# A change to a kernel

A Trainium2 kernel in raw Bass. Each change is traced through the code before it is run; then its result is given, and at the end why.

## The inputs

From the reference program:

~~~python
D_MODEL = 1024
BATCH = 1
SEQ = 2048
DEPTH = 2
N_META = 16
N_MIXERS = 2
N_CONV_LAYERS = (DEPTH + 1) // 2
N_GLA_LAYERS = DEPTH // 2
DN_ALPHA = (2 * DEPTH) ** 0.25
DN_BETA = (8 * DEPTH) ** -0.25
LN_EPS = 1e-5
RMS_EPS = 1e-6
CONV_CH = D_MODEL
CONV_TAPS = 31
CONV_IN = 3 * CONV_CH
GLA_HEADS = 4
GLA_DK = D_MODEL // 2
GLA_DV = D_MODEL
GLA_HK = GLA_DK // GLA_HEADS
GLA_HV = GLA_DV // GLA_HEADS
GLA_GATE_RANK = 16
GLA_TAU = 16.0
GLA_CHUNK = 64
GLA_IN = 2 * GLA_DK + 2 * GLA_DV + GLA_GATE_RANK
DEPTH_2 = 1
D_MIX = D_MODEL
D_ATTN = D_MIX // 2
D_POOL = D_MIX - D_ATTN
HEAD_DIM = 64
N_Q_HEADS = D_ATTN // HEAD_DIM
N_KV_HEADS = 2
Q_PER_KV = N_Q_HEADS // N_KV_HEADS
D_KV = N_KV_HEADS * HEAD_DIM
WINDOW = 128
BLOCK = 128
N_BUCKETS = 32
MAX_DISTANCE = 128
POOL_WINDOWS = (2, 4, 8, 16)
N_POOL_GROUPS = len(POOL_WINDOWS)
POOL_GROUP = D_POOL // N_POOL_GROUPS
D_IN = 2 * D_ATTN + 2 * D_KV + 2 * D_POOL
EPS = 1e-6
NEG = -1e30
_drawn_inputs = setup_inputs
def setup_inputs(seed=0):
    out = dict(first_inputs(seed))
    for name, value in second_inputs(seed + 1).items():
        if name != "x":
            out[name + "_2"] = value
    return out
def setup_inputs(seed=0):
    import zlib
    import numpy as np
    out = dict(_drawn_inputs(seed))
    spreads = {}
    factors = {'conv_b_in': 8.0,
     'conv_b_dw': 8.0,
     'conv_norm_g': 8.0,
     'conv_norm_b': 8.0,
     'conv_b_out': 2.975,
     'gla_b_a': 8.0,
     'gla_norm_g': 8.0,
     'attn_sink_2': 8.0}
    for name, (base, spread) in spreads.items():
        noise = np.random.default_rng([zlib.crc32(name.encode()), seed]).standard_normal(out[name].shape)
        drawn = base * np.exp(spread * noise) if base else spread * noise
        out[name] = __import__('jax').numpy.asarray(drawn.astype(out[name].dtype))
    for name, factor in factors.items():
        out[name] = (out[name] * factor).astype(out[name].dtype)
    return out
~~~

## The kernel

This version passes the check below. Parts that the changes do not touch are left out, as marked.

~~~python
from contextlib import ExitStack
import numpy as np
import concourse.bass as bass
from concourse import mybir
F32 = mybir.dt.float32
F16 = mybir.dt.float16
ACT = mybir.ActivationFunctionType
ALU = mybir.AluOpType
P = 128
D = 1024
KT = D // P
SEQ = 2048
META = 16
L = META + SEQ
# ... lines 15 to 18 left out
TAPS = 31
HALO = TAPS - 1
WS = 256.0
TW = [416, 416, 416, 408, 408]
TO = [sum(TW[:t]) for t in range(len(TW))]
NTT = len(TW)
PRM_TAP, PRM_BDW, PRM_BA, PRM_BG, PRM_BZ, PRM_NG, PRM_NB = 0, 31, 32, 33, 34, 35, 36
NPRM = 37
# ... lines 27 to 34 left out
    def sb(self, name, shape, dt=F32):
        return self.ctx.enter_context(self.nc.sbuf_tensor(f"{self.stage}_{name}", shape, dt))
# ... lines 37 to 41 left out
class Ahead:
    def __init__(self, nc):
        self.nc, self.sem, self.count = nc, nc.alloc_semaphore(name="loaded_ahead"), 0
        self.half = nc.alloc_semaphore(name="half_loaded_ahead")
# ... lines 46 to 51 left out
    return w_out.rearrange("(k p) n -> p k n", p=P)
def three_pass(nc, out, w_hi, w_lo, x_hi, x_lo, first, last):
    nc.tensor.matmul(out, w_hi, x_hi, start=first, stop=False)
    nc.tensor.matmul(out, w_hi, x_lo, start=False, stop=False)
    return nc.tensor.matmul(out, w_lo, x_hi, start=False, stop=last)
def conv_mix(nc, ahead, next_w, xT, conv_w, conv_prm, gate_z, H_hi, H_lo, C):
    with ExitStack() as ctx:
        m = Mem(nc, ctx, "cm")
        G, A, Z = 0, 1, 2
        LAG = 2
        NW = KT * P
# ... lines 63 to 69 stand in the diff
        w_z = [m.sb("w_z_hi", [P, 3, KT, P], F16), m.sb("w_z_lo", [P, 3, KT, P], F16)]
        prm = m.sb("prm", [P, KT * NPRM])
# ... lines 72 to 78 stand in the diff
        pj = [m.ps(f"proj{b}", [P, 512]) for b in range(4)]
        s_x = [m.sem(f"x_loaded{t}") for t in range(NTT)]
        s_xh, s_xl = m.sem("x_hi_done"), m.sem("x_lo_done")
        s_w = [m.sem("w_loaded0"), m.sem("w_loaded1")]
        s_ws, s_wh = m.sem("w_scaled"), m.sem("w_hi_done")
        s_wl, s_wlp = m.sem("w_lo_done"), m.sem("w_lo_done_pool")
        s_prm, s_ps = m.sem("prm_loaded"), m.sem("prm_scaled")
        s_mm = [m.sem("gate_psum"), m.sem("a_psum"), m.sem("z_psum")]
        s_th, s_sig, s_glu, s_sz = m.sem("tanh_done"), m.sem("sig_done"), m.sem("glu_done"), m.sem("siluz_done")
        s_read = [s_th, s_glu, s_sz]
        s_szo = [m.sem("siluz_stored0"), m.sem("siluz_stored1")]
        s_halo, s_first, s_fp, s_fs = m.sem("halo_zero"), m.sem("first_kept"), m.sem("first_products"), m.sem("first_sums")
        s_init, s_tap = m.sem("tap_sum_started"), m.sem("tap_added")
        s_base, s_ring, s_add = m.sem("c_started"), m.sem("product_done"), m.sem("product_added")
        s_end = m.sem("last_tile_done")
        sections = []
        for j in range(KT + LAG):
            for t in range(NTT):
                sections += [(j, t, G), (j, t, A)] if j < KT else []
                sections += [(j - LAG, t, Z)] if j >= LAG else []
        def bank(j, t, s):
            return pj[sections.index((j, t, s)) % 4][:, 0:TW[t]]
        def weights(h, j, s):
            return w_z[h][:, j % 3] if s == Z else w_ga[h][:, j % 2, s]
        def rows(ap):
            return ap.rearrange("p k n -> p (k n)")
        def wait_split(eng, i):
            if i < 3:
                eng.wait_ge(s_wl, i + 1)
            else:
# ... lines 109 to 120 stand in the diff
                def load_w(i):
                    if i >= 2:
                        wait_split(sp, i - 2)
                    sp.dma_start(ws[:, i % 2, :], conv_w[i]).then_inc(s_w[i % 2], 16)
                def load_x(t):
                    sp.dma_start(xs[:, :, TO[t]:TO[t] + TW[t]],
                                 xT.rearrange("(k p) n -> p k n", p=P)[:, :, TO[t]:TO[t] + TW[t]]).then_inc(s_x[t], 16)
                load_w(0)
                load_x(0)
                sp.dma_start(prm[:, :], conv_prm).then_inc(s_prm, 16)
                load_w(1)
                for t in range(1, NTT):
                    load_x(t)
                for j in range(KT + LAG):
# ... lines 135 to 138 left out
                    if j >= LAG:
                        for t in range(NTT):
                            sp.wait_ge(s_sz, (j - LAG) * NTT + t + 1)
                            sp.dma_start(gate_z[j - LAG][:, TO[t]:TO[t] + TW[t]], sz[:, t % 2, 0:TW[t]]).then_inc(s_szo[t % 2], 16)
                sp.wait_ge(s_mm[Z], KT * NTT)
                sp.dma_start(w_out_room(H_hi)[:, :, 0:512], w_out_rows(next_w)[:, :, 0:512]).then_inc(ahead.half, 16)
# ... lines 145 to 148 left out
            def _(act):
                nc.scalar.preload_act_table_set("silu_and_others")
                def split_w(j, s):
                    i = 3 * j + s
                    act.wait_ge(s_w[i % 2], 16 * (i // 2 + 1))
                    old = j - (3 if s == Z else 2)
                    if old >= 0:
                        act.wait_ge(s_mm[s], (old + 1) * NTT)
                    nc.scalar.activation(ws[:, i % 2, :], ws[:, i % 2, :], ACT.Copy, scale=WS).then_inc(s_ws, 1)
                    act.wait_ge(s_ws, i + 1)
                    nc.scalar.activation(rows(weights(0, j, s)), ws[:, i % 2, :], ACT.Copy).then_inc(s_wh, 1)
                def split_x(t):
                    act.wait_ge(s_x[t], 16)
                    nc.scalar.activation(H_hi[:, :, TO[t]:TO[t] + TW[t]], xs[:, :, TO[t]:TO[t] + TW[t]],
                                         ACT.Copy).then_inc(s_xh, 1)
                def gate(j, t):
                    i, w = j * NTT + t, TW[t]
                    act.wait_ge(s_mm[G], i + 1)
                    if i >= 2:
                        act.wait_ge(s_glu, i - 1)
                    nc.scalar.activation(sig[:, i % 2, 0:w], bank(j, t, G), ACT.Tanh, scale=0.5 / WS,
                                         bias=col(j, PRM_BG)).then_inc(s_th, 1)
                    act.wait_ge(s_th, i + 1)
                    nc.scalar.activation(sig[:, i % 2, 0:w], sig[:, i % 2, 0:w], ACT.Copy, scale=0.5, bias=0.5).then_inc(s_sig, 1)
                def silu_z(j, t):
                    act.wait_ge(s_mm[Z], j * NTT + t + 1)
                    stored = j * (3, 2)[t % 2] + t // 2
                    if stored:
# ... lines 177 to 202 stand in the diff
                pv = prm[:, :].rearrange("p (j n) -> p j n", n=NPRM)
                nc.scalar.activation(pv[:, :, 0:TAPS], pv[:, :, 0:TAPS], ACT.Copy, scale=1.0 / WS).then_inc(s_ps, 1)
                nc.scalar.activation(pv[:, :, PRM_BA:PRM_BA + 1], pv[:, :, PRM_BA:PRM_BA + 1], ACT.Copy,
                                     scale=WS).then_inc(s_ps, 1)
                nc.scalar.activation(pv[:, :, PRM_BG:PRM_BG + 1], pv[:, :, PRM_BG:PRM_BG + 1], ACT.Copy,
# ... lines 208 to 263 stand in the diff
                    if t == 0:
                        wait_split(pe, 3 * j + s)
                    if j == 0 and s == G:
                        pe.wait_ge(s_xl, t + 1)
                    if n >= 4:
                        oj, ot, os = sections[n - 4]
                        pe.wait_ge(s_read[os], oj * NTT + ot + 1)
                    hi, lo = weights(0, j, s), weights(1, j, s)
                    for k in range(KT):
                        mm = three_pass(nc, bank(j, t, s), hi[:, k, :], lo[:, k, :], H_hi[:, k, TO[t]:TO[t] + TW[t]],
                                        H_lo[:, k, TO[t]:TO[t] + TW[t]], k == 0, k == KT - 1)
                    mm.then_inc(s_mm[s], 1)
            @block.vector
            def _(dve):
                def split_w(j, s):
                    i = 3 * j + s
                    dve.wait_ge(s_wh, i + 1)
                    nc.vector.tensor_tensor(rows(weights(1, j, s)), ws[:, i % 2, :], rows(weights(0, j, s)),
                                            ALU.subtract).then_inc(s_wl, 1)
                def split_x(t):
                    dve.wait_ge(s_xh, t + 1)
                    nc.vector.scalar_tensor_tensor(out=H_lo[:, :, TO[t]:TO[t] + TW[t]], in0=xs[:, :, TO[t]:TO[t] + TW[t]], scalar=1.0,
                                                   in1=H_hi[:, :, TO[t]:TO[t] + TW[t]], op0=ALU.mult,
                                                   op1=ALU.subtract).then_inc(s_xl, 1)
                def gated(j, t):
                    i, w = j * NTT + t, TW[t]
# ... lines 290 to 353 stand in the diff
        self.fixed = isinstance(T, int)
        self.s = 4 * T + (u + 1)
        self.r = (u + 1) % 4
        self.half = 2 * T + (u + 1) // 2
        self.quarter = T + (u + 1) // 4
        self.n = META if self.fixed and self.s == 0 else P
        self.first = 0 if self.fixed and self.s == 0 else self.s * P + (META - P)
    def plus(self, d):
        return Row(self.T + (self.u + d) // 4, (self.u + d) % 4)
    def ok(self):
        return not self.fixed or 0 <= self.s <= LAST
    def of(self, dram):
        return dram[self.first:self.first + self.n, :] if self.fixed else dram[bass.ds(self.first, self.n), :]
NS = 1 + SEQ // P
LAST = NS - 1
GROUP = 4 * P
# ... lines 370 to 378 left out
def group_cols(T):
    return (0, META) if isinstance(T, int) and T < 0 else (T * GROUP + META, GROUP)
def span(ap, start, n):
    return ap[:, start:start + n] if isinstance(start, int) else ap[:, bass.ds(start, n)]
# ... lines 383 to 387 left out
def group_f32(M, k, T, start=None):
    c0, w = group_cols(T)
    start = c0 if start is None else start
    return span(M, start + k * L, w)
def group_split(M, k, T, first=0, n=None, start=None):
# ... lines 393 to 396 left out
    return span(M16, (start + k * L) * 2 + first, n), span(M16, (start + k * L) * 2 + (w + first), n)
def row_cols(H, row, h, first=None):
    first = row.first if first is None else first
    if row.fixed:
        return H[:, 4 * h:4 * h + 4, first:first + row.n]
    return H[:, 4 * h:4 * h + 4, bass.ds(first, row.n)]
def conv_out(nc, ahead, next_loads, rows_in, vecs, rows_out, norm_prm, gate_z, M, H_hi, H_lo):
    g_dram, b_dram, bias_dram = vecs
    with ExitStack() as ctx:
        m = Mem(nc, ctx, "co")
        R = 3
        GROUPS = ((0, META + 2 * P), (META + 2 * P, 2 * P)) + tuple((META + g * GROUP, GROUP) for g in range(1, SEQ // GROUP))
# ... lines 409 to 412 left out
        UNITS = {0: (1, range(KT))}
        UNITS.update({4 * T + u - 7: (T, range(2 * u, 2 * u + 2)) for T in (2, 3, 4) for u in range(4)})
# ... lines 415 to 429 left out
        sz = m.sb("silu_z", [P, R, GROUP])
# ... lines 431 to 457 left out
        def n_of(s):
            return META if s == 0 else P
        def first_of(s):
            return 0 if s == 0 else META + (s - 1) * P
# ... lines 462 to 465 left out
        def c_tile(T, k):
            return M[:, k * L + GROUPS[T][0]:k * L + sum(GROUPS[T])]
        def c_half(T, k, lo, first=0, n=None):
            c0, w = GROUPS[T]
            first += 2 * (k * L + c0) + lo * w
            return M16[:, first:first + (w if n is None else n)]
        def units(eng, s):
            T, ks = UNITS.get(s, (0, ()))
# ... lines 474 to 480 left out
        with nc.Block() as block:
            @block.sync
            def _(sp):
# ... lines 484 to 498 left out
                def vector(buf, v, sem):
                    sp.dma_start(buf[:, :], bass.AP(v.tensor, v.offset, [[0, P], [1, D]])).then_inc(sem, 16)
# ... lines 501 to 526 left out
            def _(pool):
# ... lines 528 to 532 left out
                def add_bias(s):
# ... lines 534 to 536 left out
                    nc.gpsimd.tensor_tensor(tile(s), tile(s), bias_bc[0:n_of(s), :], ALU.add).then_inc(s_xb, 1)
                def gate(T, k):
                    n, w = T * KT + k, GROUPS[T][1]
                    pool.wait_ge(c_sl, n + 1)
                    pool.wait_ge(c_sz[n % R], 16 * (n // R) + 16)
                    nc.gpsimd.tensor_tensor(sl[:, n % R, 0:w], sl[:, n % R, 0:w], sz[:, n % R, 0:w], ALU.mult).then_inc(c_m, 1)
# ... lines 543 to 546 left out
                def gated(T, ks):
                    for i, k in enumerate(ks):
                        gate(T, k)
                        if i:
                            low(T, ks[i - 1])
                    if len(ks):
                        low(T, ks[-1])
                def scale_shift(s):
# ... lines 555 to 559 left out
                    nc.gpsimd.tensor_tensor(tile(s), tile(s), b_bc[0:n_of(s), :], ALU.add).then_inc(s_h, 1)
                gated(0, range(KT))
                add_bias(0)
                for s in range(NS):
                    gated(*UNITS.get(s, (0, ())))
# ... lines 565 to 569 left out
            def _(act):
                nc.scalar.preload_act_table_set("sqrt_and_others")
                act.wait_ge(s_eps, 2)
                def square(T, k):
# ... lines 574 to 577 left out
                    nc.scalar.activation(sq[:, k % 2, 0:GROUPS[T][1]], c_tile(T, k), ACT.Square).then_inc(c_sq, 1)
                def mean_square(T):
# ... lines 580 to 582 left out
                    nc.scalar.activation(spread_of(T), spread_of(T), ACT.Sqrt, bias=eps[:, 1:2]).then_inc(c_sd, 1)
                def silu(T, k):
# ... lines 585 to 590 left out
                    nc.scalar.activation(sl[:, n % R, 0:w], c_tile(T, k), ACT.Silu, scale=prm[:, 2 * k:2 * k + 1],
                                         bias=prm[:, 2 * k + 1:2 * k + 2]).then_inc(c_sl, 1)
                def high(T, k):
                    n, w = T * KT + k, GROUPS[T][1]
                    act.wait_ge(c_m, n + 1)
                    nc.scalar.activation(c_half(T, k, 0), sl[:, n % R, 0:w], ACT.Copy).then_inc(c_hi, 1)
                def gated(T, ks, beside=None):
                    for i, k in enumerate(ks):
                        if i == 0:
                            silu(T, k)
                        if i + 1 < len(ks):
                            silu(T, ks[i + 1])
                        high(T, k)
                        if beside:
                            beside(k)
# ... lines 606 to 614 left out
                nc.scalar.activation(bias_bc[:, :], bias_bc[:, :], ACT.Copy, scale=1.0 / ALPHA).then_inc(s_bias, 1)
                gated(0, range(KT), next_squares)
                mean_square(1)
                for s in range(NS + 2):
                    gated(*UNITS.get(s, (0, ())))
# ... lines 620 to 622 left out
                    if s >= 2:
                        n, first = n_of(s - 2), first_of(s - 2)
                        for h in range(2):
                            act.wait_ge(s_tr, 2 * (s - 2) + h + 1)
                            nc.scalar.activation(H_hi[:, 4 * h:4 * h + 4, first:first + n],
                                                 pt[h][:, :].rearrange("p (k n) -> p k n", k=4)[:, :, 0:n], ACT.Copy).then_inc(s_th, 1)
                    if s < NS:
                        n, b = n_of(s), s % 2
                        act.wait_ge(s_mv, s + 1)
                        nc.scalar.activation(sd[0:n, b, 0:1], mv[0:n, b, 1:2], ACT.Sqrt, bias=eps[0:n, 0:1]).then_inc(s_sd, 1)
                        act.wait_ge(s_nm, s + 1)
                        nc.scalar.activation(tile(s), tile(s), ACT.Identity, scale=sd[0:n, b, 1:2],
                                             bias=sd[0:n, b, 2:3]).then_inc(s_u, 1)
# ... lines 636 to 640 left out
            def _(pe):
                def stats(T):
# ... lines 643 to 645 left out
                    elif T == 0:
                        pe.wait_ge(s_ones, 1)
                    for k in range(KT):
                        nc.tensor.matmul(mean(T), ones[:, :], c_tile(T, k), start=(k == 0), stop=(k == KT - 1))
# ... lines 650 to 653 left out
                def transposes(s):
                    n = n_of(s)
                    for h in range(2):
                        if s == LAST:
                            pe.wait_ge(s_lh, h + 1)
                        elif h == 0:
# ... lines 660 to 693 left out
            def _(dve):
                def split_w(h, ks):
                    c = slice(h * 512, h * 512 + 512)
                    dve.wait_ge(*((ahead.half, 16), (ahead.sem, loaded))[h])
                    for k in ks:
                        nc.vector.tensor_scalar(w_hi[:, k, c], w_in[:, k, c], WS, None, ALU.mult).then_inc(s_wh, 1)
                    for k in ks:
                        dve.wait_ge(s_wh, h * KT + k + 1)
                        nc.vector.scalar_tensor_tensor(out=w_lo[:, k, c], in0=w_in[:, k, c], scalar=WS, in1=w_hi[:, k, c],
                                                       op0=ALU.mult, op1=ALU.subtract).then_inc(s_wl, 1)
# ... lines 704 to 708 left out
                def normed(T, ks):
                    def scaled(k):
                        dve.wait_ge(c_d, T * KT + k + 1)
                        nc.vector.tensor_tensor(c_tile(T, k), c_tile(T, k), spread_of(T), ALU.mult).then_inc(c_n, 1)
                    dve.wait_ge(c_rs, T + 1)
                    for i, k in enumerate(ks):
                        nc.vector.tensor_tensor(c_tile(T, k), c_tile(T, k), mean(T), ALU.subtract).then_inc(c_d, 1)
# ... lines 716 to 720 left out
                split_w(0, range(KT // 2))
# ... lines 722 to 726 left out
                for s in range(NS + 2):
                    if s in NORMS:
                        normed(*NORMS[s])
                    if s < NS:
                        n, b, x = n_of(s), s % 2, tile(s)
                        dve.wait_ge(s_xb, s + 1)
                        for h in range(2):
                            xh = x[:, h * 512:h * 512 + 512]
                            dve.wait_ge(s_mm, 2 * s + h + 1)
                            nc.vector.scalar_tensor_tensor(out=xh, in0=po[b][h][0:n, :], scalar=1.0 / (WS * ALPHA), in1=xh,
                                                           op0=ALU.mult, op1=ALU.add).then_inc(s_t, 1)
# ... lines 738 to 747 left out
                    if s == LAST:
                        for h in range(2):
# ... lines 750 to 754 left out
                            nc.vector.tensor_tensor(tile(LAST)[:, c], tile(LAST)[:, c], b_bc[:, c], ALU.add).then_inc(s_lh, 1)
                    if s >= 2:
                        n, first = n_of(s - 2), first_of(s - 2)
                        for h in range(2):
                            dve.wait_ge(s_th, 2 * (s - 2) + h + 1)
                            nc.vector.tensor_tensor(H_lo[:, 4 * h:4 * h + 4, first:first + n],
                                                    pt[h][:, :].rearrange("p (k n) -> p k n", k=4)[:, :, 0:n],
                                                    H_hi[:, 4 * h:4 * h + 4, first:first + n], ALU.subtract).then_inc(s_tl, 1)
                    if s in STATS:
                        finish(STATS[s])
def gla_out(nc, ahead, next_loads, rows_in, vecs, rows_out, pre_g, gain, M, H_hi, H_lo):
    g_dram, b_dram = vecs
    with ExitStack() as ctx:
# ... lines 768 to 795 left out
        def half(h):
# ... lines 797 to 807 left out
        with nc.Block() as block:
            @block.sync
            def _(sp):
# ... lines 811 to 820 left out
                for buf, v in ((g_bc, g_dram), (b_bc, b_dram), (pg_bc, pre_g)):
                    sp.dma_start(buf[:, :], bass.AP(v.tensor, v.offset, [[0, P], [1, D]])).then_inc(s_vec, 16)
# ... lines 823 to 838 left out
            def _(pool):
# ... lines 840 to 844 left out
                for s in range(END):
# ... lines 846 to 848 left out
                    nc.gpsimd.tensor_tensor(tile(s), tile(s), b_bc[:, :], ALU.add).then_inc(s_h, 1)
                pool.wait_ge(s_lg, 1)
                nc.gpsimd.tensor_tensor(tile(END)[:, half(0)], tile(END)[:, half(0)], b_bc[:, half(0)], ALU.add).then_inc(s_lb, 1)
            @block.scalar
            def _(act):
                nc.scalar.preload_act_table_set("sqrt_and_others")
                act.wait_ge(s_gl, 16)
                nc.scalar.activation(gs[:, :], gs[:, :], ACT.Copy, scale=WS).then_inc(s_gs, 1)
# ... lines 857 to 863 left out
                def first_norm(s):
                    b = s % 2
                    act.wait_ge(s_mv, s + 1)
                    nc.scalar.activation(sd[:, b, 0:1], mv[:, b, 1:2], ACT.Sqrt, bias=eps[:, 0:1]).then_inc(s_sd, 1)
                    act.wait_ge(s_nm, s + 1)
                    nc.scalar.activation(tile(s), tile(s), ACT.Identity, scale=sd[:, b, 1:2], bias=sd[:, b, 2:3]).then_inc(s_u, 1)
                def second_norm(s):
# ... lines 871 to 876 left out
                    nc.scalar.activation(s2[:, b, 1:2], s2[:, b, 0:1], ACT.Sqrt, scale=1.0 / D, bias=eps[:, 1:2]).then_inc(s_sd2, 1)
                def high(s):
                    for h in range(2):
                        act.wait_ge(s_tr, 2 * s + h + 1)
                        nc.scalar.activation(columns(H_hi, s, h), turned(s, h), ACT.Copy).then_inc(s_th, 1)
# ... lines 882 to 916 left out
            def _(dve):
# ... lines 918 to 926 left out
                def residual(s):
                    b = s % 2
                    dve.wait_ge(s_in[s % 4], 16 * (s // 4) + 16)
                    for h in range(2):
                        x = tile(s)[:, half(h)]
                        dve.wait_ge(s_mm, 2 * s + h + 1)
                        nc.vector.scalar_tensor_tensor(out=x, in0=po[b][h][:, :], scalar=1.0 / (WS * ALPHA), in1=x,
                                                       op0=ALU.mult, op1=ALU.add).then_inc(s_t, 1)
                    for h in range(2):
                        dve.wait_ge(s_t, 2 * s + h + 1)
                        nc.vector.bn_stats(st[:, b, 6 * h:6 * h + 6], tile(s)[:, half(h)]).then_inc(s_bn, 1)
# ... lines 938 to 943 left out
                def normed(s):
# ... lines 945 to 949 left out
                    for h in range(2):
                        nc.vector.scalar_tensor_tensor(out=hn[:, b, half(h)], in0=tile(s)[:, half(h)], scalar=s2[:, b, 2:3],
                                                       in1=pg_bc[:, half(h)], op0=ALU.mult, op1=ALU.mult).then_inc(s_hn, 1)
# ... lines 953 to 956 left out
                for s in range(NR + 2):
# ... lines 958 to 961 left out
                    if s == END:
                        dve.wait_ge(s_u, NR)
                        for h in range(2):
                            nc.vector.tensor_tensor(tile(END)[:, half(h)], tile(END)[:, half(h)], g_bc[:, half(h)], ALU.mult).then_inc(s_lg, 1)
                        dve.wait_ge(s_lg, 2)
                        nc.vector.tensor_tensor(tile(END)[:, half(1)], tile(END)[:, half(1)], b_bc[:, half(1)], ALU.add).then_inc(s_lh, 1)
# ... lines 968 to 977 left out
NPIECE = 512
# ... lines 979 to 982 left out
    return bass.AP(ap.tensor, ap.offset, [list(x) for x in ap.ap] + [[0, n]])
# ... lines 984 to 990 left out
def gla_slot(M, i):
    first = (3 + i // 3) * L + i % 3 * NPIECE
# ... lines 993 to 997 left out
def gla_mix(nc, ahead, next_w, w_heads, w_gate, M, H_hi, H_lo):
    with ExitStack() as ctx:
# ... lines 1000 to 1016 left out
        first = m.sb("first_group", [P, 4, META])
# ... lines 1018 to 1022 left out
        og = m.sb("gated", [P, DV])
# ... lines 1024 to 1051 left out
        s_sq, s_l2, s_rst, s_og = m.sem("o_squares"), m.sem("o_log"), m.sem("o_rstd"), m.sem("gated")
# ... lines 1053 to 1097 left out
        def room(hd, a, b):
# ... lines 1099 to 1104 left out
        with nc.Block() as block:
            @block.sync
            def _(sp):
                sp.dma_start(wg[:, :], w_gate[0]).then_inc(s_wg, 16)
                for hd in range(1, GH):
                    sp.wait_ge(s_wl, 2 + PIECES * hd)
                    for a in range(0, PIECES if hd < GH - 1 else WIDE_PIECES, 4):
                        sp.dma_start(room(hd, a, a + 4), w_heads[hd, :, a * NPIECE:(a + 4) * NPIECE]).then_inc(s_ww[a // 4], 16)
# ... lines 1113 to 1170 left out
            def _(act):
# ... lines 1172 to 1176 left out
                def split(hd, qs):
                    for q in qs:
# ... lines 1179 to 1187 left out
                        nc.scalar.activation(piece(q)[0], staged(hd, q), ACT.Copy, scale=WS).then_inc(s_wh, 1)
                split(0, range(PIECES))
                act.wait_ge(s_c, NCONST + 2)
                for c in range(NG):
                    act.wait_ge(s_a1p, c + 1)
                    if c == 0:
                        nc.scalar.activation(a1m[:, :], p_lg[0:32, 0:META], ACT.Copy, scale=1.0 / WS).then_inc(s_a1, 1)
                    else:
                        r = slice(32 * (c - 1), 32 * c)
                        nc.scalar.activation(a1[r, :], (p_k, p_q)[c % 2][r, :], ACT.Copy, scale=1.0 / WS).then_inc(s_a1, 1)
                def gate(hd, G):
                    g, w = hd * NG + G, (META if G == 0 else GROUP)
                    x, l = xg[:, 0:w], lg[:, 0:w]
                    act.wait_ge(s_lg, g + 1)
                    if (v := past(g)) is not None:
                        act.wait_ge(s_k1, v)
                        act.wait_ge(s_q1, v)
                    nc.scalar.activation(x, p_lg[:, 0:w], ACT.Identity, bias=wg[:, 4 * P:4 * P + 1]).then_inc(s_x, 1)
                    act.wait_ge(s_x, g + 1)
                    nc.scalar.activation(l, x, ACT.Abs).then_inc(s_ab, 1)
                    act.wait_ge(s_ab, g + 1)
                    nc.scalar.activation(l, l, ACT.Exp, scale=-1.0).then_inc(s_e, 1)
                    act.wait_ge(s_e, g + 1)
                    nc.scalar.activation(l, l, ACT.Ln, bias=one).then_inc(s_ln, 1)
                    act.wait_ge(s_bm, g + 1)
                    nc.scalar.activation(l, x, ACT.Exp, scale=1.0 / TAU).then_inc(s_eq, 1)
                    act.wait_ge(s_eq, g + 1)
                    nc.scalar.activation(x, x, ACT.Exp, scale=-1.0 / TAU).then_inc(s_ek, 1)
                    act.wait_ge(s_sd, SD(hd, G))
                    if (v := past(chunks_done(*before_it(hd, G)))) is not None:
                        act.wait_ge(s_S, v)
                        act.wait_ge(s_kv, KV(*before_it(hd, G)))
                    for lo, hi in ((0, NSM),) if G else ((OM, OM + 1), (OR, OR + 1), (OL, OL + 1)):
                        i = nc.scalar.activation(decays(G)[:, lo:hi], smd[:, lo:hi], ACT.Exp, scale=1.0 / TAU)
                    i.then_inc(s_se, 1)
                def evac(hd, c, n):
# ... lines 1224 to 1230 left out
                    nc.scalar.activation(s[:, 0:DV], pv[0:n, 0:DV], ACT.Copy, scale=1.0 / WS).then_inc(s_v, 1)
# ... lines 1232 to 1379 left out
            def _(dve):
# ... lines 1381 to 1394 left out
                def gate(hd, G):
# ... lines 1396 to 1420 left out
                    last = bc[:, 0:w].rearrange("p (c n) -> p c n", c=nch)[:, :, w // nch - 1:w // nch].rearrange(
# ... lines 1422 to 1494 left out
QT = D // 2 // P
BAND = 3 * P
NBLK = SEQ // P
HEADS = 2 * QT
PITCH = 4 * P
WCOLS = KT * 2 * P
def band(n):
    first, last = max(n - 1, 0), min(n + 1, NBLK - 1)
# ... lines 1503 to 1510 left out
def attn_slot(M, i):
    first = (QT + i) * L if i < 4 else (QT + i - 2) * L + WCOLS // 2
    return M[:, first:first + WCOLS // 2]
def attn_first_loads(M, w_kv, w_tiles):
    half = [slice(h * (WCOLS // 2), (h + 1) * (WCOLS // 2)) for h in range(2)]
    return [(attn_slot(M, 2 * i + h), w[:, half[h]]) for i, w in enumerate((w_kv, w_tiles[0])) for h in range(2)]
def attn_mix(nc, ahead, next_w, w_tiles, onehot, rel_bias, sink, copies, M, H_hi, H_lo):
    with ExitStack() as ctx:
# ... lines 1519 to 1524 left out
        bias = m.sb("bias", [P, HEADS, BAND + 1])
# ... lines 1526 to 1530 left out
        sg = m.sb("gate", [P, 2, GROUP])
        sb = m.sb("probs", [P, 3, 2, BAND + 1])
        pts = m.sb("probsT", [P, 2, 2, BAND])
        og = m.sb("gated", [P, GROUP])
# ... lines 1535 to 1538 left out
        room = sb[:, :, :, :].rearrange("p a b n -> p (a b n)").bitcast(F16)
# ... lines 1540 to 1551 left out
        s_og, s_hi, s_lo = m.sem("gated"), m.sem("mixed_hi"), m.sem("mixed_lo")
# ... lines 1553 to 1564 left out
        def mixed(g):
            first = (g // 4) * 2 * L + 2 * (META + g % 4 * GROUP)
            return [M.bitcast(F16)[:, first + o:first + o + GROUP] for o in (0, GROUP)]
        with nc.Block() as block:
# ... lines 1569 to 1610 left out
            def _(act):
# ... lines 1612 to 1638 left out
                def gate(g):
                    par = g % 2
                    act.wait_ge(s_g, g + 1)
                    if g >= 2:
                        act.wait_ge(s_og, g - 1)
                    nc.scalar.activation(sg[:, par, :], p_g[:, :], ACT.Exp, scale=-1.0 / WS).then_inc(s_ge, 1)
                    act.wait_ge(s_ge, g + 1)
                    nc.scalar.activation(sg[:, par, :], sg[:, par, :], ACT.Ln, bias=one[:, :]).then_inc(s_gl, 1)
                    act.wait_ge(s_gl, g + 1)
                    nc.scalar.activation(sg[:, par, :], sg[:, par, :], ACT.Exp, scale=-1.0).then_inc(s_gs, 1)
# ... lines 1649 to 1656 left out
                def exps(U):
                    r, wd = U % 3, band(U % NBLK)[1] * P + 1
                    act.wait_ge(s_nm, U + 1)
                    for h in range(2):
                        nc.scalar.activation(sb[:, r, h, 0:wd], sb[:, r, h, 0:wd], ACT.Exp, scale=-1.0,
                                             bias=nm[:, r, h:h + 1], accum_out=sm[:, r, h:h + 1]).then_inc(s_ex, 1)
# ... lines 1663 to 1665 left out
                for U in range(NU + 4):
# ... lines 1667 to 1669 left out
                    if U < NU:
                        exps(U)
                        last = p == QT - 1
# ... lines 1673 to 1685 left out
            def _(pe):
# ... lines 1687 to 1706 left out
                def project(p, g, T, part, ks):
                    bank, done = ((p_q, s_q), (p_g, s_g))[part]
# ... lines 1709 to 1722 left out
                def scores(U):
                    p, n, g, u = step(U)
                    first, nk, c0 = band(n)
# ... lines 1726 to 1743 left out
                def outputs(U):
                    p, n, g, u = step(U)
                    first, nk, _ = band(n)
# ... lines 1747 to 1775 left out
            def _(dve):
# ... lines 1777 to 1791 left out
                def gate(g):
                    dve.wait_ge(s_gs, g + 1)
                    x = sg[:, g % 2, :]
                    nc.vector.scalar_tensor_tensor(out=x, in0=p_g[:, :], scalar=1.0 / WS, in1=x, op0=ALU.mult,
                                                   op1=ALU.mult).then_inc(s_sg, 1)
# ... lines 1797 to 1820 left out
                def gated(g):
                    dve.wait_ge(s_pv, 4 * g + 4)
                    dve.wait_ge(s_sg, g + 1)
                    if g:
                        dve.wait_ge(s_hi, g)
                        dve.wait_ge(s_lo, g)
                    nc.vector.tensor_tensor(og[:, :], p_ot[g % 2][:, :], sg[:, g % 2, :], ALU.mult).then_inc(s_og, 1)
# ... lines 1828 to 1855 left out
def pool_mix(nc, ahead, next_w, w_pool_in, pool_w, pool_scale, edges, M, H_hi, H_lo):
    G = len(WINDOWS)
# ... lines 1858 to 1860 left out
    with ExitStack() as ctx:
# ... lines 1862 to 1866 left out
        sg = m.sb("gate", [P, 2, SEQ])
        og = m.sb("gated", [P, GROUP])
# ... lines 1869 to 1888 left out
        def mixed(g, T):
            t16 = M.bitcast(F16)
            first = 2 * ((QT + g) * L + META + T * GROUP)
            return [span(t16, first + o, GROUP) for o in (0, GROUP)]
        with nc.Block() as block:
# ... lines 1894 to 1976 left out
            def _(dve):
# ... lines 1978 to 1986 left out
                col = 0
                done = 0
# ... lines 1989 to 2228 left out
~~~

## The check

Each version is built for the chip and then run in the instruction-level simulator with its race detector on. The run must end, and the outputs must be finite and agree with the reference within bounds. A version can fail by a data race, a semaphore race, a deadlock, NaN or inf, wrong values, a read of memory that it has not written, or a refusal by the build. The simulator fills memory that was never written with NaN and refuses most reads of bytes that still belong to an earlier tile.

## Change 1, to the kernel above

~~~diff
--- before.py
+++ after.py
@@ -63,7 +63,8 @@
         ACT_TAPS, SUM_TAPS = 1, 9
         DVE_TAPS = TAPS - ACT_TAPS - SUM_TAPS
         RING = SUM_TAPS - 1
-        BEFORE = (2, 4, 5, 5, 5)
+        HALF = SEQ // 2
+        UNITS = 2 * KT
         xs = C[:, :].rearrange("p (k n) -> p k n", k=KT)
         ws = m.sb("w_stage", [P, 2, NW])
         w_ga = [m.sb("w_ga_hi", [P, 2, 2, KT, P], F16), m.sb("w_ga_lo", [P, 2, 2, KT, P], F16)]
@@ -72,7 +73,8 @@
         glu = m.sb("glu", [P, 2, HALO + L])
         sig = m.sb("sig", [P, 2, TW[0]])
         sz = m.sb("sz", [P, 2, TW[0]])
-        prod = m.sb("tap_products", [P, 2, SEQ])
+        prod = m.sb("tap_products", [P, 3, HALF])
+        room = m.sb("first_taps", [P, 2, META, TAPS])
         first = m.sb("first_tokens", [P, KT, HALO + META])
         fsum = m.sb("first_sums", [P, KT, META])
         acc = m.ps("tap_sum", [P, SEQ])
@@ -109,12 +111,24 @@
                 eng.wait_ge(s_wlp, i - 2)
         def col(j, c):
             return prm[:, j * NPRM + c:j * NPRM + c + 1]
-        def window(j, k):
-            return glu[:, j % 2, META + k:META + k + SEQ]
-        def c_tile(j):
-            return C[:, j * L + META:(j + 1) * L]
-        def ring_before(j):
-            return j * (RING + 1)
+        def window(U, k):
+            return glu[:, (U // 2) % 2, META + k + U % 2 * HALF:META + k + U % 2 * HALF + HALF]
+        def c_unit(U):
+            return C[:, U // 2 * L + META + U % 2 * HALF:U // 2 * L + META + U % 2 * HALF + HALF]
+        def acc_unit(U):
+            return acc[:, U % 2 * HALF:U % 2 * HALF + HALF]
+        def slot(U, i):
+            if U == 0:
+                return i - 1
+            return U * (RING + 1) - 1 + (i if U == UNITS - 1 else i - 1 + (i > 6))
+        def sum_slot(U):
+            return (U + 1) * (RING + 1) - 1 + (0 if U == UNITS - 2 else 6)
+        def taps_due(j, t):
+            if j < 2:
+                early = max(0, 2 + 6 * (NTT * j + t - 3))
+            else:
+                early = 45 + 9 * (NTT * (j - 2) + t)
+            return min(early, 2 * DVE_TAPS * j + (-16, -7, -2, 7, 16)[t])
         with nc.Block() as block:
             @block.sync
             def _(sp):
@@ -177,26 +191,27 @@
                         act.wait_ge(s_szo[t % 2], 16 * stored)
                     nc.scalar.activation(sz[:, t % 2, 0:TW[t]], bank(j, t, Z), ACT.Silu, scale=1.0 / WS,
                                          bias=col(j, PRM_BZ)).then_inc(s_sz, 1)
-                def start_sum(j):
-                    act.wait_ge(s_glu, (j + 1) * NTT)
-                    if j:
-                        act.wait_ge(s_ring, ring_before(j))
-                    nc.scalar.activation(acc[:, :], window(j, TAPS - 1), ACT.Identity, scale=col(j, TAPS - 1),
-                                         bias=col(j, PRM_BDW)).then_inc(s_init, 1)
-                def start_c(j):
-                    if j == 0:
-                        act.wait_ge(s_xl, NTT)
-                    nc.scalar.activation(c_tile(j), window(j, 0), ACT.Copy, scale=col(j, 0)).then_inc(s_base, 1)
-                def product(j, i):
-                    r = ring_before(j) + i - 1
-                    if r >= 2:
-                        act.wait_ge(s_add, r - 1)
-                    nc.scalar.activation(prod[:, r % 2, :], window(j, i), ACT.Copy, scale=col(j, i)).then_inc(s_ring, 1)
-                def read_sum(j):
-                    r = ring_before(j) + RING
-                    act.wait_ge(s_tap, (j + 1) * DVE_TAPS)
-                    act.wait_ge(s_add, r - 1)
-                    nc.scalar.activation(prod[:, r % 2, :], acc[:, :], ACT.Copy).then_inc(s_ring, 1)
+                def start_sum(U):
+                    act.wait_ge(s_glu, U // 2 * NTT + (NTT if U % 2 else 3))
+                    if U >= 2:
+                        act.wait_ge(s_ring, sum_slot(U - 2) + 1)
+                    nc.scalar.activation(acc_unit(U), window(U, TAPS - 1), ACT.Identity, scale=col(U // 2, TAPS - 1),
+                                         bias=col(U // 2, PRM_BDW)).then_inc(s_init, 1)
+                def start_c(U):
+                    if U < 2:
+                        act.wait_ge(s_xl, (3, NTT)[U])
+                    nc.scalar.activation(c_unit(U), window(U, 0), ACT.Copy, scale=col(U // 2, 0)).then_inc(s_base, 1)
+                def products(U, first, last):
+                    for i in range(first, last + 1):
+                        r = slot(U, i)
+                        if r >= 3:
+                            act.wait_ge(s_add, r - 2)
+                        nc.scalar.activation(prod[:, r % 3, :], window(U, i), ACT.Copy, scale=col(U // 2, i)).then_inc(s_ring, 1)
+                def read_sum(U):
+                    r = sum_slot(U)
+                    act.wait_ge(s_tap, (U + 1) * DVE_TAPS)
+                    act.wait_ge(s_add, r - 2)
+                    nc.scalar.activation(prod[:, r % 3, :], acc_unit(U), ACT.Copy).then_inc(s_ring, 1)
                 split_w(0, G)
                 split_x(0)
                 act.wait_ge(s_prm, 16)
@@ -208,56 +223,104 @@
                                      scale=0.5).then_inc(s_ps, 1)
                 split_w(0, A)
                 act.wait_ge(s_ps, 3)
-                for j in range(KT + LAG):
-                    if 2 <= j <= KT:
-                        read_sum(j - 2)
-                    if 1 <= j <= KT:
-                        start_sum(j - 1)
-                        start_c(j - 1)
+                for j in range(KT):
+                    U = 2 * j
                     for t in range(NTT):
+                        if j and t == 0:
+                            if j >= 2:
+                                read_sum(U - 3)
+                            start_sum(U - 1)
+                            start_c(U - 1)
                         if j == 0 and t + 1 < NTT:
                             split_x(t + 1)
-                        if j < KT:
-                            gate(j, t)
-                            if t == 0:
-                                split_w(j, Z)
-                            elif t in (1, 2) and j + 1 < KT:
-                                split_w(j + 1, t - 1)
-                        if 1 <= j <= KT:
-                            for i in range(2 * t + 1, min(2 * t + 3, SUM_TAPS)):
-                                product(j - 1, i)
+                        gate(j, t)
+                        if j and t == 0:
+                            products(U - 2, 7, 8)
+                            products(U - 1, 1, 1)
+                        elif j and t == 1:
+                            products(U - 1, 2, 5)
+                        elif t == 2:
+                            if j:
+                                products(U - 1, 6, 6)
+                                read_sum(U - 2)
+                            start_sum(U)
+                            start_c(U)
+                            if j:
+                                products(U - 1, 7, 8)
+                        elif t == 3:
+                            products(U, 1, 3)
+                        elif t == 4:
+                            products(U, 4, 6)
+                        if t == 0:
+                            split_w(j, Z)
+                        elif t in (1, 2) and j + 1 < KT:
+                            split_w(j + 1, t - 1)
                         if j >= LAG:
                             silu_z(j - LAG, t)
+                read_sum(UNITS - 3)
+                start_sum(UNITS - 1)
+                start_c(UNITS - 1)
+                silu_z(KT - 2, 0)
+                products(UNITS - 2, 7, 8)
+                silu_z(KT - 2, 1)
+                read_sum(UNITS - 2)
+                products(UNITS - 1, 1, 1)
+                silu_z(KT - 2, 2)
+                products(UNITS - 1, 2, 3)
+                silu_z(KT - 2, 3)
+                products(UNITS - 1, 4, 5)
+                silu_z(KT - 2, 4)
+                products(UNITS - 1, 6, 7)
+                silu_z(KT - 1, 0)
+                products(UNITS - 1, 8, 8)
+                for t in range(1, NTT):
+                    silu_z(KT - 1, t)
             @block.gpsimd
             def _(pool):
                 def keep_first(j):
                     pool.wait_ge(s_glu, j * NTT + 1)
                     nc.gpsimd.tensor_copy(first[:, j, :], glu[:, j % 2, 0:HALO + META]).then_inc(s_first, 1)
-                def add(j, i):
-                    r = ring_before(j) + i
-                    if i == 0:
-                        pool.wait_ge(s_base, j + 1)
-                    else:
+                def add(U, r):
+                    if slot(U, 1) == r:
+                        pool.wait_ge(s_base, U + 1)
+                    if r:
                         pool.wait_ge(s_add, r)
                     pool.wait_ge(s_ring, r + 1)
-                    nc.gpsimd.tensor_tensor(c_tile(j), c_tile(j), prod[:, r % 2, :], ALU.add).then_inc(s_add, 1)
+                    nc.gpsimd.tensor_tensor(c_unit(U), c_unit(U), prod[:, r % 3, :], ALU.add).then_inc(s_add, 1)
+                def add_products(U, first, last):
+                    for i in range(first, last + 1):
+                        add(U, slot(U, i))
+                def add_sum(U):
+                    add(U, sum_slot(U))
                 def split_w(j, s):
                     i = 3 * j + s
                     pool.wait_ge(s_wh, i + 1)
                     nc.gpsimd.tensor_tensor(rows(weights(1, j, s)), ws[:, i % 2, :], rows(weights(0, j, s)),
                                             ALU.subtract).then_inc(s_wlp, 1)
-                for j in range(KT + 1):
+                for j in range(KT):
+                    U = 2 * j
                     if j >= 2:
-                        add(j - 2, RING)
-                    if j < KT:
-                        keep_first(j)
-                    for i in range(RING):
-                        if i == 2 and 1 <= j < KT:
-                            split_w(j, Z)
-                        if i in (4, 6) and j + 1 < KT:
-                            split_w(j + 1, (i - 4) // 2)
-                        if j >= 1:
-                            add(j - 1, i)
+                        add_sum(U - 3)
+                    if j:
+                        add_products(U - 2, 7, 8)
+                        add_products(U - 1, 1, 1)
+                    keep_first(j)
+                    if j:
+                        split_w(j, Z)
+                        add_products(U - 1, 2, 5)
+                    if j + 1 < KT:
+                        split_w(j + 1, G)
+                    if j:
+                        add_products(U - 1, 6, 6)
+                        add_sum(U - 2)
+                        add_products(U - 1, 7, 8)
+                    if j + 1 < KT:
+                        split_w(j + 1, A)
+                    add_products(U, 1, 6)
+                add_sum(UNITS - 3)
+                add_products(UNITS - 2, 7, 8)
+                add_sum(UNITS - 2)
+                add_products(UNITS - 1, 1, 8)
             @block.tensor
             def _(pe):
                 for n, (j, t, s) in enumerate(sections):
@@ -290,64 +353,60 @@
                     dve.wait_ge(s_mm[A], i + 1)
                     dve.wait_ge(s_sig, i + 1)
                     if t == 0 and j >= 2:
-                        dve.wait_ge(s_tap, (j - 1) * DVE_TAPS)
-                        dve.wait_ge(s_init, j - 1)
-                        dve.wait_ge(s_base, j - 1)
-                        dve.wait_ge(s_ring, ring_before(j - 1) - 1)
+                        dve.wait_ge(s_tap, 2 * (j - 1) * DVE_TAPS)
+                        dve.wait_ge(s_init, 2 * (j - 1))
+                        dve.wait_ge(s_base, 2 * (j - 1))
+                        dve.wait_ge(s_ring, slot(2 * j - 3, 8) + 1)
                         dve.wait_ge(s_first, j - 1)
                     nc.vector.scalar_tensor_tensor(
                         out=glu[:, j % 2, HALO + TO[t]:HALO + TO[t] + w], in0=bank(j, t, A), scalar=col(j, PRM_BA),
                         in1=sig[:, i % 2, 0:w], op0=ALU.add, op1=ALU.mult).then_inc(s_glu, 1)
-                def taps(j, first_tap, n):
-                    for i in range(first_tap, first_tap + n):
+                def taps(first, last):
+                    for n in range(first, last):
+                        U, i = divmod(n, DVE_TAPS)
                         if i == 0:
-                            dve.wait_ge(s_init, j + 1)
+                            dve.wait_ge(s_init, U + 1)
                         else:
-                            dve.wait_ge(s_tap, j * DVE_TAPS + i)
+                            dve.wait_ge(s_tap, n)
                         k = SUM_TAPS + i
-                        nc.vector.scalar_tensor_tensor(out=acc[:, :], in0=window(j, k), scalar=col(j, k), in1=acc[:, :],
+                        nc.vector.scalar_tensor_tensor(out=acc_unit(U), in0=window(U, k), scalar=col(U // 2, k), in1=acc_unit(U),
                                                        op0=ALU.mult, op1=ALU.add).then_inc(s_tap, 1)
-                def first_tokens():
-                    dve.wait_ge(s_first, KT)
-                    dve.wait_ge(s_wlp, 3 * KT - 3)
-                    half = KT // 2
-                    room = ws[:, :, :].rearrange("p a n -> p (a n)")[:, 0:half * META * TAPS].rearrange(
-                        "p (j t k) -> p j t k", j=half, k=TAPS)
+                def first_tokens(q):
+                    j = 2 * q
+                    dve.wait_ge(s_first, j + 2)
                     f, w = first[:, :, :], prm[:, :]
-                    for h in range(2):
-                        x = bass.AP(f.tensor, f.offset + h * half * (HALO + META),
-                                    [list(f.ap[0]), [HALO + META, half], [1, META], [1, TAPS]])
-                        taps_ = bass.AP(w.tensor, w.offset + h * half * NPRM, [list(w.ap[0]), [NPRM, half], [0, META], [1, TAPS]])
-                        if h:
-                            dve.wait_ge(s_fs, 1)
-                        nc.vector.tensor_tensor(room, x, taps_, ALU.mult).then_inc(s_fp, 1)
-                        dve.wait_ge(s_fp, h + 1)
-                        nc.vector.tensor_reduce(fsum[:, h * half:(h + 1) * half, :], room, mybir.AxisListType.X, ALU.add).then_inc(s_fs, 1)
-                    dve.wait_ge(s_fs, 2)
-                    bias = bass.AP(w.tensor, w.offset + PRM_BDW, [list(w.ap[0]), [NPRM, KT], [0, META]])
-                    nc.vector.tensor_tensor(xs[:, :, 0:META], fsum[:, :, :], bias, ALU.add).then_inc(s_fs, 1)
+                    x = bass.AP(f.tensor, f.offset + j * (HALO + META),
+                                [list(f.ap[0]), [HALO + META, 2], [1, META], [1, TAPS]])
+                    taps_ = bass.AP(w.tensor, w.offset + j * NPRM, [list(w.ap[0]), [NPRM, 2], [0, META], [1, TAPS]])
+                    if q:
+                        dve.wait_ge(s_fs, 2 * q)
+                    nc.vector.tensor_tensor(room[:, :, :, :], x, taps_, ALU.mult).then_inc(s_fp, 1)
+                    dve.wait_ge(s_fp, q + 1)
+                    nc.vector.tensor_reduce(fsum[:, j:j + 2, :], room[:, :, :, :], mybir.AxisListType.X, ALU.add).then_inc(s_fs, 1)
+                    dve.wait_ge(s_fs, 2 * q + 1)
+                    bias = bass.AP(w.tensor, w.offset + j * NPRM + PRM_BDW, [list(w.ap[0]), [NPRM, 2], [0, META]])
+                    nc.vector.tensor_tensor(xs[:, j:j + 2, 0:META], fsum[:, j:j + 2, :], bias, ALU.add).then_inc(s_fs, 1)
                 nc.vector.memset(glu[:, :, 0:HALO], 0.0).then_inc(s_halo, 1)
                 split_w(0, G)
                 split_x(0)
                 split_w(0, A)
                 dve.wait_ge(s_ps, 3)
-                for j in range(KT + 1):
-                    done = 0
+                done = 0
+                for j in range(KT):
                     for t in range(NTT):
                         if j == 0 and t + 1 < NTT:
                             split_x(t + 1)
-                        if j >= 1:
-                            taps(j - 1, done, BEFORE[t])
-                            done += BEFORE[t]
-                        if j < KT:
-                            gated(j, t)
-                            if j == 0 and t == 0:
-                                split_w(j, Z)
-                        if j == KT - 1 and t == 1:
-                            first_tokens()
-                dve.wait_ge(s_tap, KT * DVE_TAPS)
-                dve.wait_ge(s_add, ring_before(KT - 1) + RING)
-                nc.vector.tensor_tensor(c_tile(KT - 1), c_tile(KT - 1), acc[:, :], ALU.add).then_inc(s_end, 1)
+                        taps(done, taps_due(j, t))
+                        done = max(done, taps_due(j, t))
+                        if j >= KT // 2 and t == 2:
+                            first_tokens(j - KT // 2)
+                        gated(j, t)
+                        if j == 0 and t == 0:
+                            split_w(j, Z)
+                taps(done, UNITS * DVE_TAPS)
+                dve.wait_ge(s_tap, UNITS * DVE_TAPS)
+                dve.wait_ge(s_add, slot(UNITS - 1, 8) + 1)
+                nc.vector.tensor_tensor(c_unit(UNITS - 1), c_unit(UNITS - 1), acc_unit(UNITS - 1), ALU.add).then_inc(s_end, 1)
 class Row:
     def __init__(self, T, u):
         self.T, self.u = T, u
~~~

### Trace

1. Hunks in order.
- Constants: `BEFORE` goes; `HALF = 1024` and `UNITS = 16` arrive.
- SBUF: `prod` becomes [P, 3, 1024]; `room` [P, 2, 16, 31] is new.
- Helpers `window`, `c_unit`, `acc_unit`, `slot`, `sum_slot`, `taps_due` work on half-rows.
- ACT: sums, products and evacuations go per unit, on `acc`, `prod`, `C`, `s_init`, `s_base`, `s_ring`; the loop is reordered, with a `silu_z` tail.
- Pool: adds are reordered around `split_w`.
- DVE: `gated` waits, `taps` by global count, `first_tokens` in four parts, and the final add.

2. Space. Old `prod` took 2·2048·4 = 16384 bytes per partition. The new one takes 12288 and `room` 3968, 16256 together. The total shrinks. `acc` remains 4 banks beside the 4 `proj` banks; each half is exactly 2 banks.

3. Slot numbers, 21 DVE taps and `RING + 1` = 9. U=0: slots 0..7. U=1: base 8, so i=1..6 are 8..13 and i=7,8 are 15,16; `sum_slot(0)` = 8+6 = 14. U=2: 17..22, 24, 25, with `sum_slot(1)` = 23. U=14: 125..130, 132, 133, with `sum_slot(13)` = 131. `sum_slot(14)` = 134 and U=15 gives 135..142. This makes 128 + 15 = 143 distinct slots.

4. Does ACT issue them in that order? j=0: 0..5. j=1: t=0 gives 6, 7, 8; t=1 gives 9..12; t=2 gives 13, `read_sum(0)` 14, then 15, 16; t=3,4 give 17..22. j=2 starts with `read_sum(1)` = 23, then 24, 25, 26. Tail: 131, 132, 133, 134, 135..142. Pool has the same sequence: j=1 adds 6, 7, 8, 9..12, 13, 14, 15, 16, 17..22. The orders agree.

5. Ring reuse. ACT waits `s_add, r - 2` before writing `prod[r % 3]`, so add r−3 is finished. Pool waits `s_ring, r + 1` and, if r is nonzero, `s_add, r`, which orders each in-place add on `C`. The first add of a unit also waits `s_base, U + 1`. Each of these semaphores is incremented by one engine. The ring closes.

6. Glu coverage. An even unit at k=30 reads columns 46..1069; three tiles fill 30..1277. `start_sum` waits `U // 2 * NTT + 3`, enough. An odd unit ends at 2094 = `HALO + L`, and waits all five. Later products sit behind that wait on ACT. DVE taps wait `s_init, U + 1`. Halo columns come from the DVE memset, issued before any `s_glu` increment; the Trainium skill calls the VectorE queue strict FIFO.

7. Overwriting glu. `gated(j, 0)` for j≥2 waits 42(j−1) taps, 2(j−1) starts and bases, `slot(2j-3, 8) + 1` products and the kept first tokens. For j=2: 42, 2, 2, 17, 1. Unit 1's last slot is 16, so 17 covers every ACT reader of units 0 and 1.

8. `C` aliases `xs`. `start_c(0)` writes columns 16..1039 of row 0; x tiles 0..2 cover 0..1247, and `s_xl` ≥ 3 shows those were split. Loads of tiles 3 and 4 begin at 1248. `start_c(1)` waits 5; later units follow it on ACT. `first_tokens` writes only columns 0..15, outside every `c_unit`.

9. PSUM. `start_sum(U)` waits `sum_slot(U-2) + 1`, the evacuation of that half; evacuation waits `(U + 1) * DVE_TAPS`. DVE taps in one half and ACT in the other use different banks. The skill's PSUM page makes collisions a matter of the same bank and quadrant, so this closes.

10. Could the tap schedule deadlock?
- j=0 gives at t=0..2 bounds −16, −7, −2, empty ranges; then 2 and 8. Tap 0 needs `start_sum(0)`, issued at ACT t=2 after three gated tiles; DVE has issued those before (0,3).
- j=1: 14, 20, 26, 32, 38. `read_sum(0)` needs 21, met before `gated(1,2)`. Unit 1 starts at tap 21, and its `start_sum` is at ACT (1,0).
- j=2: 45 at t=0 against 42 for `read_sum(1)`; 63 at t=2 against exactly 63 for `read_sum(2)`.
- j=3, t=2: 108 against 105. j=7: 270 against 252, then 288 against 273.

The cap at t=0, 42j−16, enters unit 2j−1, whose `start_sum` precedes `gate(j,0)`. At t=2 the cap is 42j−2, below unit 2j, so the ACT wait for `gated(j,2)` is met. At t=3 unit 2j has been started. After the loop `done` is 306; `read_sum(13)` needs 294, then `start_sum(15)` lets DVE pass 315 while `read_sum(14)` waits just for 315.

11. Weight splits among the moved products. ACT now runs products before `split_w`. Pool j≥1: `split_w(j,Z)` needs ACT's t=0 split; it stands before adds of products 2..5, issued by ACT at t=1. `split_w(j+1,G)` stands after those adds, before product 6 (t=2). `split_w(j+1,A)` stands after products 7, 8, which ACT issues before that split at t=2. At j=0 both splits precede any add, and ACT issues both before `products(0,1,3)`. Pool order of splits is i = 3, 4, 5, 6, …, matching `wait_split`. Lines 135 to 138, the SP loads, are left out; the split order they depend on is unchanged, and SP's stores still wait `s_sz` in `silu_z` order.

12. PE feedback: with triples, `(j,2,G)` needs the bank of `(j-2,0,Z)`, read by `silu_z` at the end of t=0. `(j,2,A)` needs `(j,1,G)`, read by `gate(j,1)`. Neither is behind `start_sum(U)`. The tail keeps all ten remaining `silu_z` calls, in order.

13. `first_tokens(q)`: `s_fs` rises by two per call, waits are 2q and 2q+1; `s_fp` is q+1. q=3 at j=7 waits `s_first` 8, which Pool gives after `gated(7,0)`; DVE calls it at t=2, so it is reachable. Index maximum 15+30 = 45 is below 46. Using `room` in place of `ws` removes the need for the dropped `s_wlp` wait. `fsum` and bias are [P, 2, 16], matching the destination.

14. End: DVE waits 336 taps and `slot(15,8) + 1` = 143 adds, equal to the total, then adds half 1 of `acc` for unit 15; units 0..14 went through `read_sum`. Every tap, 0, 1..8, 9..29 and 30, is applied once.

15. Forecast: no fault was found. The riskiest access is ACT's evacuation at (j,2), tight at j=2, closed by `early = 45 + 9 * (NTT * (j - 2) + t)` giving exactly 63. The version is expected to pass.

Verdict before the run: it passes the check (chance of passing: 90 in 100).

### Result

The version passed the check. It also gave the right result on a Trainium2 chip.

## Why change 1 passed

A near version deadlocked:

~~~text
DeadlockException: Deadlock detected!
simulate(): machine quiescent with 13 timeline(s) still parked — deadlock:
  Core 0: ACT waits for DVE, DVE waits for ACT.
  The program has branches, so an instruction said to be still to come may never run.
  Core 0: ACT is stuck at I-237 (Activation, kernel.py:203): cm_x_lo_done (Sem108) is 4 and must be >= 5. DVE I-4556 (TensorScalarPtr, kernel.py:348) would add 1, but DVE is stuck at it.
  Core 0: DVE is stuck at I-4556 (TensorScalarPtr, kernel.py:348): cm_x_hi_done (Sem107) is 4 and must be >= 5. ACT I-243 (Activation, kernel.py:176) would add 1, but comes 3 instructions after I-237, where ACT is stuck.
  Core 0: SP is stuck at I-69 (DMACopy, 
~~~

From that version to this one:

~~~diff
--- before.py
+++ after.py
@@ -199,6 +199,6 @@
                                          bias=col(U // 2, PRM_BDW)).then_inc(s_init, 1)
                 def start_c(U):
-                    if U == 0:
-                        act.wait_ge(s_xl, NTT)
+                    if U < 2:
+                        act.wait_ge(s_xl, (3, NTT)[U])
                     nc.scalar.activation(c_unit(U), window(U, 0), ACT.Copy, scale=col(U // 2, 0)).then_inc(s_base, 1)
                 def products(U, first, last):
~~~

The easy break was the wait in `start_c(0)`. In the ACT loop at j = 0, t = 2, `split_x(t + 1)` is `split_x(3)`. ACT has then issued splits 0 to 3, and `split_x(4)` comes only at t = 3. DVE's `split_x` first does `dve.wait_ge(s_xh, t + 1)`, so while ACT stands in `start_c(0)` the count `s_xl` cannot pass 4.

The line `act.wait_ge(s_xl, (3, NTT)[U])` asks unit 0 for 3, which is reachable. It is also enough: `c_unit(0)` is columns 16 to 1039 of row 0, and tiles 0 to 2 of `xs`, the same memory, cover 0 to 1247. Unit 1 asks for 5 at j = 1, after every split.

The near version asked unit 0 for `NTT`, 5. Its message shows the cycle: ACT stuck with `cm_x_lo_done` at 4 of 5, DVE stuck with `cm_x_hi_done` at 4 of 5, and the ACT instruction that would add the fifth coming 3 instructions after the stuck one.

The deciding rule comes from the code and the message: an engine must not wait for a count that depends on its own later instruction.

The trace in hindsight. The forecast was right. Step 8 came nearest: "`s_xl` ≥ 3 shows those were split" proves that 3 is enough against overwriting `xs`. It did not test whether ACT could receive that count at (0,2), and step 10's deadlock hunt covers only the tap schedule. The near version broke exactly there: 4 is reachable, 5 is not.

Recounting gives 143 slots, 336 taps, bounds 2 and 8 at j = 0, 63 at (2,2), 306 after the loop, and 16256 bytes.

Step 11 rests partly on the left-out SP load lines. The pass settles its doubt about the moved weight splits in the simulator, and the correct chip result agrees. Step 15 named the tap bound of 63 as riskiest; that bound holds.

To carry over. When work is split into units and moved earlier in an engine's loop, check each wait for both enough and reachable: count which increments depend on that engine's own later instructions, as with `s_xl` on ACT and DVE here.
